# A change to a kernel

A Trainium2 kernel in raw Bass. Each change is traced through the code before it is run; then its result is given, and at the end why.

## The inputs

From the reference program:

~~~python
D_MODEL = 1024
BATCH = 1
SEQ = 1024
DEPTH = 1
D_MIX = D_MODEL
C_CONV = D_MIX // 4
C_POOL = D_MIX // 4
C_ATTN = D_MIX - C_CONV - C_POOL
DIFF_HEADS = 4
DIFF_HEAD_DIM = C_ATTN // (2 * DIFF_HEADS)
CONV_WIDTH = 31
POOL_WINDOWS = (2, 4, 8, 16)
POOL_GROUP = C_POOL // len(POOL_WINDOWS)
N_IN = 2 * C_CONV + C_POOL + 3 * C_ATTN
N_EXPERT_GROUPS = 4
EXPERTS_PER_GROUP = 4
N_EXPERTS = N_EXPERT_GROUPS * EXPERTS_PER_GROUP
D_EXPERT = D_MODEL // 4
MOE_TOP_K = 2
ATTN_BLOCK = 128
NORM_EPS = 1e-6
DEPTH_2 = 2
PLE_DIM = 256
EPS = 1e-6
MLA_HEADS = 4
MLA_Q_RANK = 384
MLA_KV_RANK = 256
MLA_NOPE = 128
MLA_ROPE = 64
MLA_V = 128
MLA_WIDTH = MLA_HEADS * MLA_V
ROPE_THETA = 10000.0
Q_BLOCK = 128
GLA_HEADS = 4
GLA_DK = 64
GLA_DV = 128
GLA_WIDTH = GLA_HEADS * GLA_DV
GLA_GATE_RANK = 16
GLA_TAU = 16.0
GLA_CHUNK = 64
D_MIX_2 = MLA_WIDTH + GLA_WIDTH
D_IN = sum(IN_SPLITS)
_drawn_inputs = setup_inputs
def setup_inputs(seed=0):
    out = dict(first_inputs(seed))
    for name, value in second_inputs(seed + 1).items():
        if name != "x":
            out[name + "_2"] = value
    return out
def setup_inputs(seed=0):
    import zlib
    import numpy as np
    out = dict(_drawn_inputs(seed))
    spreads = {}
    factors = {'conv_b': 3.333,
     'conv_ln_g': 4.686,
     'conv_ln_b': 5.549,
     'conv_pw_b': 3.004,
     'pool_scale': 4.021,
     'q_norm_g': 4.034,
     'k_norm_g': 3.552,
     'attn_sub_norm_g': 2.822,
     'router_g_b': 7.978,
     'router_e_b': 8.0,
     'ln_mix_2': 3.304,
     'mla_q_norm_2': 8.0,
     'mla_kv_norm_2': 8.0,
     'gla_b_gate_fwd_2': 4.463,
     'gla_b_gate_bwd_2': 4.271,
     'gla_out_norm_2': 6.697,
     'ple_norm_2': 8.0,
     'final_norm_2': 2.791}
    for name, (base, spread) in spreads.items():
        noise = np.random.default_rng([zlib.crc32(name.encode()), seed]).standard_normal(out[name].shape)
        drawn = base * np.exp(spread * noise) if base else spread * noise
        out[name] = __import__('jax').numpy.asarray(drawn.astype(out[name].dtype))
    for name, factor in factors.items():
        out[name] = (out[name] * factor).astype(out[name].dtype)
    return out
~~~

## The kernel

This version passes the check below. Parts that the changes do not touch are left out, as marked.

~~~python
from contextlib import ExitStack
import numpy as np
import concourse.bass as bass
from concourse import mybir
F32 = mybir.dt.float32
F32R = mybir.dt.float32r
I32 = mybir.dt.int32
U32 = mybir.dt.uint32
ALU = mybir.AluOpType
ACT = mybir.ActivationFunctionType
AX = mybir.AxisListType
ds = bass.ds
P = 128
S = 1024
D = 1024
NT = S // P
KD = D // P
HALF = 512
# ... lines 19 to 37 left out
V_AG, V_FG, V_CB, V_LG, V_LB, V_PB, V_PS, V_QG, V_KG, V_SG, V_CW = 0, 8, 16, 18, 20, 22, 24, 26, 27, 28, 29
NV1 = V_CW + 2 * TAPS
L_MIX, L_PLE, L_QN, L_KVN, L_GB, L_GO = 0, 8, 16, 19, 21, 25
# ... lines 41 to 60 left out
    def link(self, ins):
        self.n += 1
        ins.then_inc(self.semaphore, 1)
        self.eng.wait_ge(self.semaphore, self.base + self.n)
def settle(eng, semaphore):
    eng.sem_inc(semaphore, 1)
def accumulate(pe, o, pairs):
    last = len(pairs) - 1
    for i, (l, r) in enumerate(pairs):
        mm = pe.matmul(o, l, r, start=(i == 0), stop=(i == last))
    return mm
def accumulate_split(pe, o, parts, before=None):
    last = len(parts) - 1
    for i, (lh, ll, rh, rl) in enumerate(parts):
        if before is not None:
            before(i)
        pe.matmul(o, lh, rh, start=(i == 0), stop=False)
        pe.matmul(o, lh, rl, start=False, stop=False)
        mm = pe.matmul(o, ll, rh, start=False, stop=(i == last))
    return mm
def program(nc, A, out):
    ctx = ExitStack()
    with ctx:
        def sb(name, shape, dt=F32):
            return ctx.enter_context(nc.sbuf_tensor(name, shape, dt))
        def sem(name):
            return ctx.enter_context(nc.semaphore(name))
# ... lines 88 to 90 left out
        H = sb("H", [P, NT, D])
        HT = sb("HT", [P, KD, S])
        MIX = sb("MIX", [P, KD, S])
        WF = sb("WF", [P, 4, KD, P])
        WT = sb("WT", [P, 2, KD, HALF])
        X = sb("X", [P, 10240])
        xn = sb("xn", [P, 2, D])
        assert nc.sbuf_base == big + 4 * (3 * KD * S + 4 * KD * P + 2 * KD * HALF + 10240 + 2 * D)
        row = 4 * KD * S
        HTr = nc.alloc_sbuf_tensor_at("HT_hi", [P, KD, S], F32R, offset=big + row)
        MIXr = nc.alloc_sbuf_tensor_at("MIX_lo", [P, KD, S], F32R, offset=big + 2 * row)
        WTr = nc.alloc_sbuf_tensor_at("WT_lo", [P, 2, KD, HALF], F32R, offset=big + 3 * row + 4 * 4 * KD * P)
        X_at = big + 3 * row + 4 * 4 * KD * P + 4 * 2 * KD * HALF
        WF_at, WT_at = big + 3 * row, big + 3 * row + 4 * 4 * KD * P
        WFr = nc.alloc_sbuf_tensor_at("WF_lo", [P, 4, KD, P], F32R, offset=WF_at)
        wb_hi = nc.alloc_sbuf_tensor_at("WB_hi", [P, 3, KD, P], F32R, offset=X_at)
        wc_hi = [nc.alloc_sbuf_tensor_at("WQ_hi", [P, KD, HALF], F32R, offset=X_at + 4 * 4 * S),
                 nc.alloc_sbuf_tensor_at("WK_hi", [P, KD, HALF], F32R, offset=WF_at), WTr[:, 1, :, :]]
# ... lines 109 to 114 stand in the diff
        ident = sb("ident", [P, P])
        ones = sb("ones", [P, P])
        vec1 = sb("vec1", [P, NV1])
# ... lines 118 to 125 left out
        rope_w = sb("rope", [P, S + PADP])
        rope = rope_w[:, 0:S]
# ... lines 128 to 132 left out
        ps = ctx.enter_context(nc.psum_tensor("ps", [P, 8, HALF], F32))
        psf = ps[:, :, :].rearrange("p b n -> p (b n)")
        def bank(b, n=HALF, at=0):
            return ps[:, b, at:at + n]
        def quads(b):
            return ps[:, b, :].rearrange("p (c n) -> p c n", n=P)
        xn_dram = nc.dram_tensor("xn_dram", (S, D), F32).ap()
        h_dram = nc.dram_tensor("h_dram", (S, D), F32).ap()
# ... lines 141 to 145 left out
        WTf = WT[:, :, :, :].rearrange("p s k n -> p (s k n)")
# ... lines 147 to 231 left out
        Hlo = Hr[:, :, :, :].rearrange("p t k n -> p t (k n)")
        kr_hi, kr_lo = Hlo[:, 3, :], Hlo[:, 7, :]
        gv = [slot(WFf, 2), slot(WFf, 3)]
        lrz = xn[:, 1, :]
        reset = shared[:, 0:S]
        mask_f, mask_b = shared[:, S:S + P], shared[:, S + P:S + 2 * P]
        y_tok = [[slot(X, t) for t in range(NT)], [slot(WTf, t) for t in range(NT)]]
        c_q = [slot(X, i) for i in range(3)]
        c_kv = [slot(X, 3), slot(X, 4)]
        kr = slot(X, 5)
# ... lines 242 to 251 stand in the diff
        sgp = slot(WFf, 0).rearrange("p (b n) -> p b n", b=2)
        fgain = rope[:, :]
        krr = slot(X, 8)
        kr0 = xn[64:P, 1, :]
        pos_i = X[:, 7 * S:8 * S].bitcast(I32)
        ang, turns = slot(X, 8), slot(X, 9)
        UNITS = [("kl", 0, C_KR, 96)]
# ... lines 259 to 263 left out
        UNITS += [("ga", i, C_GA + i * P, P) for i in range(4)]
# ... lines 265 to 268 left out
        W_LAYER = [sum(W_DMAS[s::2]) for s in range(2)]
        FILLS = [("p", 0, j) for j in range(8)]
        STEPS = 4 * NT + 2
# ... lines 272 to 279 stand in the diff
        const_in, ag_in, idready = sem("const_in"), sem("ag_in"), sem("idready")
        n_ss, n_rs, n_xn = sem("n_ss"), sem("n_rs"), sem("n_xn")
        n_tp, n_ht = sem("n_tp"), sem("n_ht")
# ... lines 283 to 286 left out
        c_red, c_rs, c_qn, c_tp, c_tev = (sem(n) for n in ("c_red", "c_rs", "c_qn", "c_tp", "c_tev"))
# ... lines 288 to 296 left out
        wo_w, wo_ready, wo_evac = sems("wo_w", 2), sem("wo_ready"), sem("wo_evac")
# ... lines 298 to 309 left out
        v2_in, vl_ready, row_in, rope_set = (
            sem(n) for n in ("v2_in", "vl_ready", "row_in", "rope_set"))
        z_ready, lz_ready, hz_ready, wg_in, kr_done = (sem(n) for n in ("z_ready", "lz_ready", "hz_ready", "wg_in", "kr_done"))
# ... lines 313 to 318 stand in the diff
        for h in range(4):
            more = h < 3
# ... lines 321 to 327 left out
        l_ms, l_r, l_c = sem("l_ms"), sem("l_r"), sem("l_c")
        wh_ready, wl_ready, mx_hi, mx_lo = sem("wh_ready"), sem("wl_ready"), sem("mx_hi"), sem("mx_lo")
        uw, f_ready, f_evac = sems("uw", 2), sem("f_ready"), sems("f_evac", 2)
        a_s, a_neg, a_e, a_p, a_t, a_tev = sem("a_s"), sem("a_neg"), sem("a_e"), sem("a_p"), sems("a_t", 2), sems("a_tev", 2)
        p_in, p_tp, p_ev, pg_ready, pg_sg, pg_evac = sem("p_in"), sem("p_tp"), sem("p_ev"), sem("pg_ready"), sem("pg_sg"), sem("pg_evac")
        f_out, out_st = sem("f_out"), sem("out_st")
        settled = sem("settled")
        block = ctx.enter_context(nc.Block())
        def nt_act(act, N, t, ready, stored=None, squares=None, scale=True):
            if t < NT:
# ... lines 338 to 342 left out
                act.activation(xn[:, t % 2, :] if squares is None else squares, H[:, t, :], ACT.Square, accum_out=ss[:, t:t + 1]).then_inc(n_ss, 1)
            if t >= 1 and scale:
# ... lines 345 to 348 left out
                act.activation(xn[:, (t - 1) % 2, :], H[:, t - 1, :], ACT.Copy, scale=rs[:, t - 1:t]).then_inc(n_xn, 1)
# ... lines 350 to 365 left out
        def nt_dve(dve, N, t, gain, to=HT):
# ... lines 367 to 407 left out
        def o_hi(act, n, k):
            if k == 0:
                act.wait_ge(wo_w[n], 16)
# ... lines 411 to 415 left out
        def mix1_hi(act, t):
            ts = slice(t * P, (t + 1) * P)
            act.activation(HTr[:, :, ts], MIX[:, :, ts], ACT.Copy).then_inc(mx_hi, 1)
        def mix1_lo(dve, t):
            dve.wait_ge(mx_hi, NT + t + 1)
            ts = slice(t * P, (t + 1) * P)
            dve.tensor_tensor(MIXr[:, :, ts], MIX[:, :, ts], HTr[:, :, ts].bitcast(F32), ALU.subtract).then_inc(mx_lo, 1)
# ... lines 423 to 437 left out
                layer(L)
        def unit_evac(L, u, half):
# ... lines 440 to 445 stand in the diff
        def _(sp):
            for p in range(2):
                sp.sem_inc(xn_st[p], 16)
            for t in range(NT):
                sp.dma_start(H[:, t, :], A["x"][0, t * P:(t + 1) * P, :]).then_inc(x_in[t], 16)
            def vec(dst, src):
                sp.dma_start(dst, src).then_inc(const_in, 16)
            for u in range(6):
                c, kind = u // 3, u % 3
                if u == 3:
                    with nc.allow_non_contiguous_dma(reason="gains and biases, one value a partition"):
# ... lines 457 to 468 left out
                        for g in range(4):
                            r = slice(64 * (g % 2), 64 * (g % 2) + 64)
                            sp.dma_start(pwb[r, g // 2, r], A["pool_w"][0, g]).then_inc(pw_in, 16)
# ... lines 472 to 474 left out
                sp.dma_start(WF[:, kind, :, :], A["w_in"][0, :, c0:c0 + P].rearrange("(k p) c -> p k c", p=P)).then_inc(b_w[kind], 16)
# ... lines 476 to 539 left out
            for t in range(NT):
                for k in range(2):
                    sp.dma_start(y_tok[k][t], y_dram[k * S + t * P:k * S + (t + 1) * P, :]).then_inc(x_in[t], 16)
            def layer(L):
                win = A["w_in_2"][ds(L, 1)].rearrange("a (k p) c -> p (a k) c", p=P)
                def up_weights(h):
                    s = h % 2
                    wq = A["w_uq_2"][ds(L, 1)].rearrange("a (k p) c -> p (a k) c", p=P)
                    sp.dma_start(uq[s][:, :, 0:192], wq[:, :, h * 192:h * 192 + 192]).then_inc(uw[s], 16)
                    sp.dma_start(uq[s][:, :, 192:224], wq[:, :, h * 192 + 160:h * 192 + 192]).then_inc(uw[s], 16)
                    sp.dma_start(uq[s][:, :, 224:256], wq[:, :, h * 192 + 128:h * 192 + 160]).then_inc(uw[s], 16)
                    sp.dma_start(ukv[s], A["w_ukv_2"][ds(L, 1), :, h * 256:h * 256 + 256].rearrange("a (k p) c -> p (a k) c", p=P)).then_inc(uw[s], 16)
                for u, (kind, i, c0, n) in enumerate(UNITS):
# ... lines 553 to 555 left out
                    if u == 1:
                        for t in range(NT):
                            sp.wait_ge(h_in, L * NT + (t + 1))
                            settle(sp, settled)
                            sp.dma_start(h_dram[t * P:(t + 1) * P, :], H[:, t, :]).then_inc(h_st[2 * t // NT], 16)
                        sp.wait_ge(h_in, L * NT + NT)
                        settle(sp, settled)
                    if (kind, i) == ("ga", 0):
                        up_weights(0)
                    if kind == "kl":
                        for to, c, m in ((0, C_KR, 64), (64, C_LR, 32)):
                            sp.dma_start(WF[:, 1 - u % 2, :, to:to + m], win[:, :, c:c + m]).then_inc(u_w[u % 2], 16)
                    else:
                        sp.dma_start(WF[:, 1 - u % 2, :, 0:n], win[:, :, c0:c0 + n]).then_inc(u_w[u % 2], 16)
                    if u == 1:
                        sp.wait_ge(z_ready, L * 5 + 1)
# ... lines 572 to 592 stand in the diff
                    sp.wait_ge(wo_ready, L * 2 * NT + (n + 3) * NT)
                    sp.dma_start(WT[:, n, :, :], A["w_ple_gate_2"][ds(L, 1), :, n * HALF:(n + 1) * HALF]
                                 .rearrange("a (k p) c -> p (a k) c", p=P)).then_inc(wo_w[n], 16)
            layers(sp, layer)
            sp.dma_start(fgain, A["final_norm_2"].rearrange("(a d) -> a d", a=1).to_broadcast([P, D])).then_inc(row_in, 16)
            for t in range(NT):
                sp.wait_ge(f_out, t + 1)
                sp.dma_start(out[0, t * P:(t + 1) * P, :], HT[:, t, :]).then_inc(out_st, 16)
            sp.wait_ge(out_st, 16 * NT)
        @block.gpsimd
        def _(pool):
# ... lines 604 to 613 left out
            pool.affine_select(out=shared[:, 0:S], in_=shared[:, 0:S], pattern=[[-1, S]], compare_op=ALU.is_ge, fill=NEG,
                               base=S - P, channel_multiplier=1).then_inc(idready, 1)
            nt_pool(pool, chain, 0, scale=True)
            for n in range(2 * NT):
                pool.wait_ge(c_red, n + 1)
                if n >= 2:
                    pool.wait_ge(c_qn, n - 1)
                chain.link(pool.tensor_scalar(qsum[:, n % 2, :], qsum[:, n % 2, :], 1.0 / DH, EPS, ALU.mult, ALU.add))
                pool.tensor_tensor(qrs[:, n % 2, :], qsum[:, n % 2, :], mhalf[:, :], ALU.pow).then_inc(c_rs, 1)
            pool.wait_ge(p_ready, 4)
            W0 = S + PADP
            for c in range(2):
# ... lines 626 to 633 left out
                for lo, ww in ((0, wA), (64, wB)):
# ... lines 635 to 639 left out
                    last = pool.tensor_tensor(pp[r, 2 * PADP:W0], ww[r, 2 * PADP:W0], pp[r, 2 * PADP:W0], ALU.subtract)
# ... lines 641 to 703 left out
            def scatter(i, o):
# ... lines 705 to 711 left out
                pool.indirect_dma_start(out=y_dram[:, :], out_offset=bass.IndirectOffsetOnAxis(ap=dst_of[:, p, 0:1].bitcast(U32), axis=0),
                                        in_=yb[:, p, :], in_offset=None, bounds_check=2 * S - 1, oob_is_err=False).then_inc(m_sc[p], 16)
# ... lines 714 to 724 left out
            def layer(L):
                hc = Chain(pool, pool_chain, L * 2 * NT + base)
                pool.wait_ge(h_in, L * NT + NT)
                pool.tensor_copy(vl[:, :], vec2[:, ds(L, 1), :].rearrange("p a n -> p (a n)")).then_inc(vl_ready, 1)
                def unit_lo(u):
# ... lines 730 to 732 left out
                    pool.tensor_tensor(WFr[:, w, :, 0:n], WF[:, w, :, 0:n], wu_hi[:, w, :, 0:n].bitcast(F32), ALU.subtract).then_inc(ul_ready, 1)
                unit_lo(0)
                pool.memset(wgs, 0.0)
                pool.memset(WT[:, 0, :, :], 0.0).then_inc(z_ready, 1)
                pool.wait_ge(n_tp, L * 2 * NT + (3 * NT + 2))
                settle(pool, settled)
# ... lines 739 to 741 left out
                settle(pool, settled)
                pool.memset(MIX[:, 0:4, :], 0.0).then_inc(z_ready, 1)
                for u in range(2, 16):
                    unit_lo(u)
                pool.wait_ge(kr_done, L + 1)
# ... lines 747 to 759 stand in the diff
            layers(pool, layer)
        @block.scalar
        def _(act):
            with nc.allow_non_contiguous_dma(reason="a gain, one value a partition"):
                act.dma_start(vec1[:, V_AG:V_AG + 8], A["attn_norm_g"][0].rearrange("(c p) -> p c", p=P)).then_inc(ag_in, 16)
            for t in range(NT):
                nt_act(act, 0, t, lambda t: (x_in[t], 16), squares=psf[:, 6 * HALF:8 * HALF], scale=False)
# ... lines 767 to 776 left out
            for c in range(2):
# ... lines 778 to 785 left out
                for half in range(2):
                    n = 6 * c + 4 + half
                    act.wait_ge(b_ready, n + 1)
                    act.activation(p_pad[:, c, PADP + half * HALF:PADP + (half + 1) * HALF], bank(n % 2), ACT.Copy).then_inc(b_evac[n % 2], 1)
# ... lines 790 to 906 left out
            PER = 4 * 2 + 4 + 2
# ... lines 908 to 915 left out
            def layer(L):
                hc = Chain(act, act_chain, L * PER)
                def unit_hi(u):
                    w, n = 1 - u % 2, UNITS[u][3]
                    act.wait_ge(u_w[u % 2], L * 16 * W_LAYER[u % 2] + 16 * W_SOFAR[u])
                    act.activation(wu_hi[:, w, :, 0:n], WF[:, w, :, 0:n], ACT.Copy).then_inc(uh_ready, 1)
# ... lines 922 to 928 left out
                def evac(kind, i, between=None):
                    u = UI[(kind, i)]
                    for half in range(2):
                        hs = slice(half * HALF, (half + 1) * HALF)
                        act.wait_ge(u_ready, L * 2 * NU + 2 * u + half + 1)
                        if kind == "kl":
                            for to, at, m in ((0, 0, 64), (64, 32, 32), (96, 0, 32)):
                                act.activation(krr[to:to + m, hs], ps[at:at + m, half, :], ACT.Copy)
                            act.wait_ge(lz_ready, L + 1)
                            o = act.activation(lrz[0:32, hs], ps[64:96, half, :], ACT.Copy)
                        if kind in ("gq", "gk"):
                            if i == 1:
                                act.wait_ge(*gla(L, "q", 1))
                            dup, scale = (q_dup, 64 ** -0.5) if kind == "gq" else (k_dup, 1.0)
                            for h in range(2):
                                for r in range(2):
                                    o = act.activation(dup[h][64 * r:64 * r + 64, hs], ps[64 * h:64 * h + 64, half, :], ACT.Copy, scale=scale)
                        if kind == "gv":
                            o = act.activation(gv[i % 2][:, hs], bank(half), ACT.Copy)
                        if kind == "gg":
                            o = act.activation(MIX[:, 4 + i, hs], bank(half), ACT.Silu)
                        if kind == "ga":
                            o = act.activation(MIX[:, i, hs], bank(half), ACT.Silu)
                        if kind in ("cq", "ckv"):
# ... lines 953 to 959 stand in the diff
                            act.activation(to[i][:, hs], bank(half), ACT.Copy)
                            o = act.activation(sq[i][:, hs], bank(half), ACT.Square)
                        o.then_inc(u_evac[half], 1)
                        if 1 <= u < NU - 1 and half == 0:
                            unit_hi(u + 1)
                        if half == 0 and between is not None:
                            between()
                    if kind == "gv":
                        for half in range(2):
                            act.wait_ge(v_tp, L * 8 + (2 * i + half + 1))
                            act.activation(gv[i % 2][:, half * HALF:(half + 1) * HALF], bank(half), ACT.Copy).then_inc(v_ev, 1)
                def gate(h):
# ... lines 972 to 974 left out
                    for half in range(2):
                        hs, bias = slice(half * HALF, (half + 1) * HALF), vl[:, L_GB + h:L_GB + h + 1]
# ... lines 977 to 1009 left out
                def inv_rms(to, b, width, done):
# ... lines 1011 to 1013 left out
                    act.activation(to, to, ACT.Exp, scale=-0.5).then_inc(done, 1)
# ... lines 1015 to 1024 left out
                for h in range(4):
# ... lines 1026 to 1030 left out
                    evac(*under[h][1])
# ... lines 1032 to 1034 left out
                    evac(*under[h][2], between=lambda: rms(h))
                evac("ckv", 1)
                act.wait_ge(l_ms, L * 2 + 1)
                inv_rms(r_q, 2, 384, l_r)
# ... lines 1039 to 1059 stand in the diff
                        act.wait_ge(wo_w[n], L * 32 + (32 + 16 * (i // 2)))
                    act.activation(w_hi[n][:, k, :], WT[:, n, k, :], ACT.Copy).then_inc(wh_ready, 1)
                def mix_hi(t):
                    ts = slice(t * P, (t + 1) * P)
# ... lines 1064 to 1069 stand in the diff
                        act.wait_ge(a_neg, L * 4 * NT + g + 1)
                        if g >= 2:
                            act.wait_ge(a_t[1], L * 4 * NT + g - 1)
                        act.activation(xn[:, g % 2, :], psf[:, (2 + 2 * (g % 2)) * HALF:(4 + 2 * (g % 2)) * HALF], ACT.Exp, scale=MLA_SCALE,
                                       bias=sm[:, g % 2, 1:2], accum_out=sm[:, g % 2, 2:3]).then_inc(a_e, 1)
# ... lines 1075 to 1089 stand in the diff
                act.wait_ge(f_evac[fv % 2], fill_evac(L, fv))
                act.wait_ge(f_ready, L * NF + NF)
                for t in range(3):
                    mix_hi(t)
                for u in range(NT):
# ... lines 1095 to 1097 left out
                for b in range(4):
                    act.wait_ge(p_tp, L * 4 + b + 1)
                    act.activation(pT[:, b // 2, (b % 2) * HALF:(b % 2 + 1) * HALF], bank(2 + b), ACT.Copy).then_inc(p_ev, 1)
# ... lines 1101 to 1130 left out
        def _(pe):
# ... lines 1132 to 1135 left out
            for u in range(6):
                pe.wait_ge(wl_ready, u + 1)
                for half in range(2):
                    n, hs = 2 * u + half, slice(half * HALF, (half + 1) * HALF)
# ... lines 1140 to 1187 left out
            for g in range(NB + 5):
                if g < NB:
# ... lines 1190 to 1193 left out
                    for m in range(2):
                        if g >= 1:
                            pe.wait_ge(s_max, 2 * g + m - 1)
                        for j in range((W + HALF - 1) // HALF):
                            w = min(HALF, W - j * HALF)
                            mm = pe.matmul(bank(2 * m + j, w), qz[h % 2][m][:, b * P:(b + 1) * P], kT[:, h, j * HALF:j * HALF + w], start=True, stop=True)
# ... lines 1200 to 1259 left out
            def gate_up(i, o, ks):
# ... lines 1261 to 1265 left out
                for k in ks:
                    mm = pe.matmul(bank(2 + p), hgT[:, p, k, :], WT[:, p, k, :], start=(k == 0), stop=(k == KD - 1))
# ... lines 1268 to 1275 left out
            def down(i, o):
# ... lines 1277 to 1280 left out
                for n in range(2):
                    mm = accumulate(pe, bank(6 + n), [(actT[:, p, k, :], wd[:, p, k, n * HALF:(n + 1) * HALF]) for k in range(2)])
# ... lines 1283 to 1298 left out
            def layer(L):
                def unit(kind, i, between=None):
# ... lines 1301 to 1306 left out
                    for half in range(2):
# ... lines 1308 to 1312 left out
                        m, hs = UNITS[u][3], slice(half * HALF, (half + 1) * HALF)
                        mm = accumulate_split(pe, ps[0:m, half, :].rearrange("p (t n) -> p t n", t=4),
# ... lines 1315 to 1319 left out
                    if kind == "gv":
                        for half in range(2):
                            pe.wait_ge(u_evac[half], unit_evac(L, u, half))
                            for t in range(4):
                                at = (4 * half + t) * P
                                tp = pe.transpose(bank(half, P, t * P), gv[i % 2][:, at:at + P], ident[:, :])
                            tp.then_inc(v_tp, 1)
                def gates(h):
# ... lines 1328 to 1334 left out
                    for half in range(2):
                        mm = pe.matmul(bank(2 + half), wgs[:, h, :], lrz[:, half * HALF:(half + 1) * HALF], start=True, stop=True)
                    mm.then_inc(g_pe, 1)
                def inner(h):
# ... lines 1339 to 1341 left out
                    for d, kk in enumerate((kf, kb)):
                        for t in range(NT):
                            mm = pe.matmul(bank(2 + 2 * d + t // 4, P, (t % 4) * P), kk[:, t * P:(t + 1) * P], q_in[:, t * P:(t + 1) * P], start=True, stop=True)
# ... lines 1345 to 1350 left out
                def states(h):
# ... lines 1352 to 1354 left out
                    for c in range(NCH):
                        t = c // 2
                        mm = pe.matmul(bank(2 + c // 4, P, (c % 4) * P), (ks_even, ks_odd)[c % 2][:, t * P:(t + 1) * P], gv[h % 2][:, t * P:(t + 1) * P], start=True, stop=True)
                    mm.then_inc(g_pe, 1)
                def outputs(h):
                    pe.wait_ge(*gla(L, "st", h))
                    for t in range(NT):
                        ts = slice(t * P, (t + 1) * P)
                        mm = accumulate(pe, bank(6 + t // 4, P, (t % 4) * P), [(gv[h % 2][:, ts], Af[:, ts]), (gv[h % 2][:, ts], Ab[:, ts]),
                                                                             (st[:, 2 * t, :], q_even[:, ts]), (st[:, 2 * t + 1, :], q_odd[:, ts])])
                    mm.then_inc(g_pe, 1)
                def squares(h):
                    pe.wait_ge(*gla(L, "sq", h))
                    for half in range(2):
                        mm = pe.matmul(bank(4 + half), ones[:, :], sqg[:, half * HALF:(half + 1) * HALF], start=True, stop=True)
# ... lines 1370 to 1392 left out
                for half in range(2):
                    accumulate(pe, bank(6 + half), [(ones[:, :], q[:, half * HALF:(half + 1) * HALF]) for q in sq_kv])
                pe.drain().then_inc(l_ms, 1)
                for i in range(1, 4):
                    unit("ga", i)
                for half in range(2):
                    pe.wait_ge(u_evac[half], unit_evac(L, NU - 1, half))
                def fill(f):
                    kind, h, j = FILLS[f]
                    pe.wait_ge(f_evac[f % 2], L * (NF // 2) + f // 2 + 1)
                    o = bank(f % 2)
# ... lines 1404 to 1413 stand in the diff
                            for t in range(4):
                                ts = slice((4 * (j % 2) + t) * P, (4 * (j % 2) + t + 1) * P)
# ... lines 1416 to 1433 stand in the diff
                    if g < 4 * NT:
                        h, b, s = g // NT, g % NT, 4 * (g // NT % 2)
                        if b == 0:
                            for j in (4, 5):
                                fv = FI[("p", h, j)]
                                pe.wait_ge(f_evac[fv % 2], fill_evac(L, fv))
                        if g >= 2:
                            pe.wait_ge(a_e, L * 4 * NT + g - 1)
# ... lines 1442 to 1454 stand in the diff
                        q = g - 1
                        pe.wait_ge(a_p, L * 4 * NT + q + 1)
                        for half in range(2):
                            if q >= 1:
                                pe.wait_ge(a_tev[half], L * 4 * NT + q)
                            for k in range(4):
                                tp = pe.transpose(bank(6 + half, P, k * P), xn[:, q % 2, (4 * half + k) * P:(4 * half + k + 1) * P], ident[:, :])
                            tp.then_inc(a_t[half], 1)
                assert f == NF
                for i in range(2):
                    pe.wait_ge(f_evac[i], L * (NF // 2) + NF // 2 + 1)
                for n in range(2):
                    pe.wait_ge(wl_ready, L * 4 * KD + W_1 + (n + 1) * KD)
                    for t in range(NT):
# ... lines 1469 to 1472 left out
                        accumulate_split(pe, bank(u % 2), [(HTr[:, k, ts], MIXr[:, k, ts], w_hi[n][:, k, :], WTr[:, n, k, :]) for k in range(KD)]).then_inc(wo_ready, 1)
# ... lines 1474 to 1502 left out
        def _(dve):
# ... lines 1504 to 1554 left out
            for n in range(2 * NT + 2):
# ... lines 1556 to 1574 left out
                if n >= 2:
                    q = n - 2
                    dve.wait_ge(c_tp, q + 1)
                    to, gc = (qT, V_QG) if q < NT else (kT, V_KG)
# ... lines 1579 to 1581 left out
            for half in range(2):
                hs = slice(half * HALF, (half + 1) * HALF)
# ... lines 1584 to 1587 left out
            for half in range(2):
                hs = slice(half * HALF, (half + 1) * HALF)
# ... lines 1590 to 1764 left out
            PER = 166
            def layer(L):
                hc = Chain(dve, dve_chain, L * (PER or 0) + base)
# ... lines 1768 to 1812 left out
                def causal(h):
                    dve.wait_ge(*gla(L, "a", h))
                    dve.wait_ge(z_ready, L * 5 + 2)
# ... lines 1816 to 1821 left out
                def scan_states(h):
# ... lines 1823 to 1826 left out
                    for c in range(1, NCH):
# ... lines 1828 to 1830 left out
                        if c < NCH - 1:
                            hc.link(o)
                    o.then_inc(g_dve, 1)
                def finish(h):
# ... lines 1835 to 1837 left out
                    for half in range(2):
                        hs = slice(half * HALF, (half + 1) * HALF)
                        o = dve.tensor_tensor(sqg[:, hs], bank(6 + half), sqg[:, hs], ALU.mult)
                    hc.link(o)
# ... lines 1842 to 1849 stand in the diff
                gate(0)
                products(0)
# ... lines 1852 to 1858 left out
                for j, (lat, g0, r) in enumerate(((c_q, L_QN, r_q), (c_kv, L_KVN, r_kv))):
                    dve.wait_ge(l_r, L * 2 + j + 1)
# ... lines 1861 to 1888 stand in the diff
                    dve.wait_ge(wh_ready, L * 4 * KD + W_1 + (i * KD + k + 1))
                    dve.tensor_tensor(WTr[:, n, k, :], WT[:, n, k, :], w_hi[n][:, k, :].bitcast(F32), ALU.subtract).then_inc(wl_ready, 1)
                def mix_lo(j, t):
                    dve.wait_ge(mx_hi, mx_at(L, 1 + j, t))
# ... lines 1893 to 1902 stand in the diff
                for g in range(STEPS):
                    if 1 <= g <= 4 * NT:
                        q = g - 1
                        dve.wait_ge(a_e, L * 4 * NT + q + 1)
                        hc.link(dve.reciprocal(sm[:, q % 2, 3:4], sm[:, q % 2, 2:3]))
                        dve.tensor_scalar(xn[:, q % 2, :], xn[:, q % 2, :], sm[:, q % 2, 3:4], None, ALU.mult).then_inc(a_p, 1)
                    if g < 4 * NT:
                        dve.wait_ge(a_s, L * 4 * NT + g + 1)
                        hc.link(dve.tensor_reduce(sm[:, g % 2, 0:1], psf[:, (2 + 2 * (g % 2)) * HALF:(4 + 2 * (g % 2)) * HALF], AX.X, ALU.max))
                        dve.tensor_scalar(sm[:, g % 2, 1:2], sm[:, g % 2, 0:1], -MLA_SCALE, None, ALU.mult).then_inc(a_neg, 1)
# ... lines 1913 to 1928 stand in the diff
                    mix_lo(0, t)
                for u in range(2 * NT):
# ... lines 1931 to 1933 left out
                    if n == 0:
                        dve.wait_ge(x_in[t], L * 16 + 80)
                    dve.wait_ge(wo_ready, L * 2 * NT + (2 * NT + u + 1))
                    hh = H[:, t, n * HALF:(n + 1) * HALF]
# ... lines 1938 to 1976 left out
def kernel(**inputs):
# ... lines 1978 to 1980 left out
    arrays, A = {}, {}
    for name, a in list(inputs.items()) + [("kc", shape_constants())]:
        a = np.ascontiguousarray(a)
        arrays["in_" + name] = a
        A[name] = nc.dram_tensor("in_" + name, a.shape, mybir.dt.from_np(a.dtype), kind="ExternalInput").ap()
# ... lines 1986 to 1988 left out
~~~

## The check

Each version is built for the chip and then run in the instruction-level simulator with its race detector on. The run must end, and the outputs must be finite and agree with the reference within bounds. A version can fail by a data race, a semaphore race, a deadlock, NaN or inf, wrong values, a read of memory that it has not written, or a refusal by the build. The simulator fills memory that was never written with NaN and refuses most reads of bytes that still belong to an earlier tile.

## Change 1, to the kernel above

~~~diff
--- before.py
+++ after.py
@@ -109,6 +109,14 @@
         w_hi = [nc.alloc_sbuf_tensor_at(f"W_hi{i}", [P, KD, HALF], F32R, offset=X_at + 4 * KD * P * i) for i in (0, 6)]
         wu_hi = nc.alloc_sbuf_tensor_at("WU_hi", [P, 2, KD, P], F32R, offset=X_at + 4 * 9 * S)
         Hr = nc.alloc_sbuf_tensor_at("H_lo", [P, NT, KD, P], F32R, offset=big)
+        cq_hi = nc.alloc_sbuf_tensor_at("CQ_hi", [P, 3, S], F32R, offset=WT_at)
+        cq_lo = nc.alloc_sbuf_tensor_at("CQ_lo", [P, 3, S], F32R, offset=X_at)
+        uq_hi = [nc.alloc_sbuf_tensor_at("UQa_hi", [P, 3, 2 * P], F32R, offset=WF_at + 4 * 3328),
+                 nc.alloc_sbuf_tensor_at("UQb_hi", [P, 3, 2 * P], F32R, offset=X_at + 4 * 5 * S)]
+        uq_lo = [nc.alloc_sbuf_tensor_at("UQa_lo", [P, 3, 2 * P], F32R, offset=WF_at + 4 * 2048),
+                 nc.alloc_sbuf_tensor_at("UQb_lo", [P, 3, 2 * P], F32R, offset=WF_at)]
+        PTr = [nc.alloc_sbuf_tensor_at("PTa", [P, 2, KD, 2 * P], F32R, offset=WT_at + 4 * 4 * S),
+               nc.alloc_sbuf_tensor_at("PTb", [P, 2, KD, 2 * P], F32R, offset=X_at + 4 * 6 * S)]
         w1_hi = [nc.alloc_sbuf_tensor_at("W1a_hi", [P, KD, HALF], F32R, offset=X_at), None]
         w1_hi[1] = (nc.alloc_sbuf_tensor_at("W1b_hi", [P, 6, HALF], F32R, offset=WF_at + 4 * KD * P),
                     nc.alloc_sbuf_tensor_at("W1c_hi", [P, 2, HALF], F32R, offset=X_at + 4 * 5 * S))
@@ -242,10 +250,10 @@
         sq_q = [slot(X, 6), slot(X, 7), slot(WTf, 0)]
         sq_kv = [xn[:, 1, :], slot(X, 8)]
         r_q, r_kv = slot(WTf, 4), slot(X, 6)
-        PT = [WTf[:, 4 * S:8 * S].rearrange("p (k q) -> p k q", k=KD), X[:, 6 * S:10 * S].rearrange("p (k q) -> p k q", k=KD)]
         uq = [WFf[:, o:o + 768].rearrange("p (k n) -> p k n", k=3) for o in (2048, 0)]
         ukv = [WFf[:, o + 768:o + 1280].rearrange("p (k n) -> p k n", k=2) for o in (2048, 0)]
         rtmp = WFf[0:64, 1280:1792]
+        rot = WTf[0:64, 3 * S:3 * S + HALF]
         p_tok = slot(WFf, 0, 2).rearrange("p (t c) -> p t c", t=NT)
         wpp = slot(WFf, 2, 2).rearrange("p (c n) -> p c n", c=2)
         pT = slot(X, 4, 2).rearrange("p (c t) -> p c t", c=2)
@@ -272,8 +280,8 @@
         for g in range(STEPS):
             if g // NT + 1 < 4 and g < 4 * NT:
                 FILLS.append(("p", g // NT + 1, g % NT))
-            if g >= 5 and (g - 2) % 4 == 3:
-                FILLS.append(("v", (g - 2) // 4, 0))
+            if g >= 3 and g % 2 == 1:
+                FILLS.append(("v", (g - 3) // 2, 0))
         NF = len(FILLS)
         FI = {f: i for i, f in enumerate(FILLS)}
         x_in = sems("x_in", NT)
@@ -313,6 +321,8 @@
         uh_ready, ul_ready = sem("uh_ready"), sem("ul_ready")
         v_tp, v_ev = sem("v_tp"), sem("v_ev")
         h_st, fh_ready = sems("h_st", 2), sem("fh_ready")
+        C_DONE = 2 * NT
+        cqh_ready, cql_ready, uqh_ready, uql_ready, pt_hi = c_red, c_rs, c_qn, c_tp, c_tev
         u_w, u_ready, u_evac = sems("u_w", 2), sem("u_ready"), sems("u_evac", 2)
         g_pe, g_act, g_dve = sem("g_pe"), sem("g_act"), sem("g_dve")
         GLA_STEPS = {g_pe: [("z", 0)], g_act: [("t", 0), ("e", 0)], g_dve: [("d", 0), ("k", 0), ("q", 0)]}
@@ -440,6 +450,9 @@
             return L * NU + (u + 2)
         def mx_at(L, j, t):
             return L * 3 * NT + (2 * NT + j * NT + t + 1)
+        FH_AT = {0: 0, 1: 1, 4: 2, 5: 3, 6: 4, 7: 5}
+        def fill_hi(L, h, j):
+            return L * 4 * len(FH_AT) + h * len(FH_AT) + FH_AT[j] + 1
         def fill_evac(L, f):
             return L * (NF // 2) + (f // 2 + 2)
         @block.sync
@@ -572,21 +585,23 @@
                         for r, name in ((0, "gla_w_gate_fwd_2"), (1, "gla_w_gate_bwd_2")):
                             sp.dma_start(wgs[16 * r:16 * r + 16, :, 64 * r:64 * r + 64],
                                          A[name][ds(L, 1)].rearrange("a r (h d) -> r (a h) d", h=4)).then_inc(wg_in, 16)
-                sp.dma_start(WT[:, 0, :, :], A["w_out_2"][ds(L, 1), :, 0:HALF].rearrange("a (k p) c -> p (a k) c", p=P)).then_inc(wo_w[0], 16)
                 sp.wait_ge(u_ready, L * 2 * NU + 2 * NU)
                 up_weights(1)
                 for h in (2, 3):
                     sp.wait_ge(f_ready, L * NF + FI[("p", h - 2, 7)] + 1)
                     up_weights(h)
-                sp.wait_ge(f_ready, L * NF + FI[("v", 6, 0)] + 1)
+                sp.wait_ge(f_ready, L * NF + FI[("p", 3, 7)] + 1)
+                sp.dma_start(WT[:, 0, :, :], A["w_out_2"][ds(L, 1), :, 0:HALF].rearrange("a (k p) c -> p (a k) c", p=P)).then_inc(wo_w[0], 16)
+                sp.wait_ge(f_ready, L * NF + FI[("v", 14, 0)] + 1)
                 sp.dma_start(WT[:, 1, :, :], A["w_out_2"][ds(L, 1), :, HALF:D].rearrange("a (k p) c -> p (a k) c", p=P)).then_inc(wo_w[1], 16)
                 sp.wait_ge(a_s, L * 4 * NT + 4 * NT)
                 for half in range(2):
                     sp.wait_ge(h_st[half], L * 64 + 64)
                 settle(sp, settled)
-                for t in range(NT):
+                for t in (0, 1, 2, 3, 4, 6, 7):
                     sp.dma_start(H[:, t, :], h_dram[t * P:(t + 1) * P, :]).then_inc(x_in[t], 16)
                 sp.wait_ge(f_ready, L * NF + NF)
+                sp.dma_start(H[:, 5, :], h_dram[5 * P:6 * P, :]).then_inc(x_in[5], 16)
                 sp.dma_start(p_tok, A["p_2"][ds(L, 1), 0].rearrange("a (t p) c -> p (a t) c", p=P)).then_inc(p_in, 16)
                 sp.dma_start(wpp, A["w_ple_proj_2"][ds(L, 1)].rearrange("a (k p) c -> p (a k) c", p=P)).then_inc(p_in, 16)
                 for n in range(2):
@@ -747,13 +762,17 @@
                 pool.wait_ge(*gla(L, "kt", 3))
                 pool.wait_ge(ul_ready, L * NU + 16)
                 settle(pool, settled)
-                pool.memset(kr[64:P, :], 0.0).then_inc(z_ready, 1)
+                pool.tensor_copy(kr[64:P, :], kr0).then_inc(z_ready, 1)
                 pool.wait_ge(z_ready, L * 5 + 3)
                 settle(pool, settled)
                 pool.tensor_copy(kr[0:64, :], kr0).then_inc(hz_ready, 1)
-                pool.wait_ge(hz_ready, L * 2 + 1)
+                pool.wait_ge(hz_ready, L + 1)
                 for u in range(16, NU):
                     unit_lo(u)
+                for h in range(4):
+                    pool.wait_ge(uqh_ready, C_DONE + L * 4 + h + 1)
+                    settle(pool, settled)
+                    pool.tensor_tensor(uq_lo[h % 2][:, :, :], uq[h % 2], uq_hi[h % 2][:, :, :].bitcast(F32), ALU.subtract).then_inc(uql_ready, 1)
                 nt_pool(pool, hc, L * 2 + 3)
                 nt_pool(pool, hc, L * 2 + 4)
                 assert hc.n == 2 * NT
@@ -953,7 +972,7 @@
                             if (kind, i) == ("cq", 0):
                                 act.wait_ge(*gla(L, "q", 3))
                             if (kind, i) == ("ckv", 0):
-                                act.wait_ge(hz_ready, L * 2 + 1)
+                                act.wait_ge(hz_ready, L + 1)
                             if (kind, i) == ("ckv", 1):
                                 act.wait_ge(*gla(L, "done", 3))
                             to, sq = (c_q, sq_q) if kind == "cq" else (c_kv, sq_kv)
@@ -1039,21 +1058,24 @@
                 evac("ga", 0)
                 act.wait_ge(l_ms, L * 2 + 2)
                 inv_rms(r_kv, 6, 256, l_r)
+                def latent_hi(i):
+                    act.wait_ge(l_c, L * 2 + 1)
+                    act.activation(cq_hi[:, i, :], c_q[i], ACT.Copy).then_inc(cqh_ready, 1)
+                def up_hi(h):
+                    act.wait_ge(uw[h % 2], L * 128 + 64 * (h // 2) + 64)
+                    act.activation(uq_hi[h % 2][:, :, :], uq[h % 2], ACT.Copy).then_inc(uqh_ready, 1)
+                up_hi(0)
                 for i in range(1, 4):
-                    evac("ga", i)
+                    evac("ga", i, between=lambda: latent_hi(i - 1))
                 act.activation(kr_hi, kr, ACT.Copy).then_inc(z_ready, 1)
-                for s in (1, 5):
-                    o = act.activation(HTr[64:P, s, :], kr[64:P, :], ACT.Copy)
-                o.then_inc(hz_ready, 1)
                 assert hc.n == PER, hc.n
                 def fill(f):
                     kind, h, j = FILLS[f]
                     if kind != "p" or j in (2, 3):
                         return
                     act.wait_ge(f_ready, L * NF + f + 1)
-                    at = (0, 0, None, None, 2, 2, 3, 3)[j]
-                    to = (HT if at == 3 else HTr)[:, 4 * (h % 2) + at, (j % 2) * HALF:(j % 2 + 1) * HALF]
-                    act.activation(to, bank(f % 2), ACT.Copy).then_inc(f_evac[f % 2] if at == 3 else fh_ready, 1)
+                    to = HTr[:, 4 * (h % 2) + (0, 0, None, None, 2, 2, 3, 3)[j], (j % 2) * HALF:(j % 2 + 1) * HALF]
+                    act.activation(to, bank(f % 2), ACT.Copy).then_inc(fh_ready, 1)
                 def weights_hi(i, k):
                     n = i % 2
                     if k == 0:
@@ -1064,6 +1086,9 @@
                     act.activation(HTr[:, :, ts], MIX[:, :, ts], ACT.Copy).then_inc(mx_hi, 1)
                 for f in range(8):
                     fill(f)
+                    if f == 5:
+                        act.wait_ge(z_ready, L * 5 + 5)
+                        up_hi(1)
                 f = 8
                 for g in range(STEPS):
                     if g < 4 * NT:
@@ -1075,15 +1100,18 @@
                     if g < 3 * NT:
                         fill(f)
                         f += 1
-                    if g >= 5 and (g - 2) % 4 == 3:
+                    if g >= 3 and g % 2 == 1:
                         f += 1
                     if 1 <= g <= 4 * NT:
                         q = g - 1
-                        G = q // 4
-                        act.wait_ge(a_t[1], L * 4 * NT + q + 1)
-                        if G >= 2 and q % 4 == 0:
+                        G = q // 2
+                        if G >= 2 and q % 2 == 0:
                             act.wait_ge(f_ready, L * NF + FI[("v", G - 2, 0)] + 1)
-                        act.activation(PT[G % 2][:, 4:8, (q % 4) * P:(q % 4 + 1) * P], quads(7), ACT.Copy).then_inc(a_tev[1], 1)
+                        for i in range(2):
+                            act.wait_ge(a_t[i], L * 4 * NT + q + 1)
+                            act.activation(PTr[G % 2][:, 0, 4 * i:4 * i + 4, (q % 2) * P:(q % 2 + 1) * P], quads(6 + i), ACT.Copy).then_inc(pt_hi, 1)
+                    if g in (4, 12):
+                        up_hi(g // 8 + 2)
                     if g >= STEPS - KD:
                         weights_hi(0, g - (STEPS - KD))
                 fv = FI[("v", 7, 0)]
@@ -1404,10 +1432,11 @@
                     if kind == "p":
                         s, hs = h % 2, slice((j % 2) * HALF, (j % 2 + 1) * HALF)
                         if j == 0:
+                            pe.wait_ge(uql_ready, C_DONE + L * 4 + h + 1)
                             pe.wait_ge(uw[s], L * 128 + 64 * (h // 2) + 64)
                         if j < 4:
-                            c = (j // 2) * P
-                            mm = accumulate(pe, o, [(uq[s][:, k, c:c + P], c_q[k][:, hs]) for k in range(3)])
+                            cs = slice((j // 2) * P, (j // 2 + 1) * P)
+                            mm = accumulate_split(pe, o, [(uq_hi[s][:, k, cs], uq_lo[s][:, k, cs], cq_hi[:, k, hs], cq_lo[:, k, hs]) for k in range(3)])
                         elif j < 6:
                             mm = accumulate(pe, o, [(ukv[s][:, k, 0:P], c_kv[k][:, hs]) for k in range(2)])
                         else:
@@ -1416,18 +1445,20 @@
                                 mm = accumulate(pe, bank(f % 2, P, t * P), [(c_kv[k][:, ts], ukv[s][:, k, P:2 * P]) for k in range(2)])
                     else:
                         G = h
-                        hd = G // 2
+                        hd = G // 4
                         for i in range(2):
-                            pe.wait_ge(a_tev[i], L * 4 * NT + 4 * G + 4)
+                            pe.wait_ge(a_tev[i], L * 4 * NT + 2 * G + 2)
                             fv = FI[("p", hd, 6 + i)]
                             if fv % 2 != f % 2:
                                 pe.wait_ge(f_evac[fv % 2], fill_evac(L, fv))
-                        mm = accumulate(pe, o, [(HT[:, 4 * (hd % 2) + 3, k * P:(k + 1) * P], PT[G % 2][:, k, :]) for k in range(KD)])
+                        s = 4 * (hd % 2)
+                        mm = accumulate_split(pe, bank(f % 2, 2 * P), [(HTr[:, s + 3, k * P:(k + 1) * P], Hlo[:, s + 1, k * P:(k + 1) * P], PTr[G % 2][:, 0, k, :], PTr[G % 2][:, 1, k, :])
+                                                                       for k in range(KD)])
                     mm.then_inc(f_ready, 1)
                 pe.wait_ge(l_c, L * 2 + 2)
+                pe.wait_ge(cql_ready, C_DONE + L * 3 + 3)
                 for f in range(8):
                     fill(f)
-                pe.wait_ge(hz_ready, L * 2 + 2)
                 pe.wait_ge(z_ready, L * 5 + 5)
                 f = 8
                 for g in range(STEPS):
@@ -1442,13 +1473,17 @@
                         for half in range(2):
                             hs = slice(half * HALF, (half + 1) * HALF)
                             qs = slice(b * P, (b + 1) * P)
-                            mm = accumulate_split(pe, bank(2 + 2 * (g % 2) + half), [(HTr[:, s, qs], Hlo[:, s, qs], HTr[:, s + 2, hs], Hlo[:, s + 2, hs]),
-                                                                                     (HTr[:, s + 1, qs], Hlo[:, s + 1, qs], kr_hi[:, hs], kr_lo[:, hs])])
+                            o = bank(2 + 2 * (g % 2) + half)
+                            pe.matmul(o, HTr[:, s, qs], HTr[:, s + 2, hs], start=True, stop=False)
+                            pe.matmul(o, HTr[:, s, qs], Hlo[:, s + 2, hs], start=False, stop=False)
+                            pe.matmul(o, Hlo[:, s, qs], HTr[:, s + 2, hs], start=False, stop=False)
+                            pe.matmul(o, HTr[:, s + 1, qs], kr_hi[:, hs], start=False, stop=False)
+                            mm = pe.matmul(o, HTr[:, s + 1, qs], kr_lo[:, hs], start=False, stop=True)
                         mm.then_inc(a_s, 1)
                     if g < 3 * NT:
                         fill(f)
                         f += 1
-                    if g >= 5 and (g - 2) % 4 == 3:
+                    if g >= 3 and g % 2 == 1:
                         fill(f)
                         f += 1
                     if 1 <= g <= 4 * NT:
@@ -1842,8 +1877,8 @@
                     dve.scalar_tensor_tensor(out=MIX[:, 4 + h, :], in0=sqg, scalar=vl[:, L_GO:L_GO + 1], in1=MIX[:, 4 + h, :], op0=ALU.mult, op1=ALU.mult).then_inc(g_dve, 1)
                 def rotate(to, src, hs, tmp):
                     dve.tensor_tensor(tmp, src[64:P, :], rope[64:P, hs], ALU.mult)
-                    hc.link(dve.tensor_tensor(to[0:64, hs], src[0:64, :], rope[0:64, hs], ALU.mult))
-                    return dve.tensor_tensor(to[0:64, hs], to[0:64, hs], tmp, ALU.add)
+                    hc.link(dve.tensor_tensor(to, src[0:64, :], rope[0:64, hs], ALU.mult))
+                    return dve.tensor_tensor(to, to, tmp, ALU.add)
                 for half in range(2):
                     dve.wait_ge(u_evac[half], unit_evac(L, 0, half))
                 rotate(kr0, krr, slice(0, S), q_in[64:P, :]).then_inc(kr_done, 1)
@@ -1861,28 +1896,29 @@
                     for i, c in enumerate(lat):
                         o = dve.scalar_tensor_tensor(out=c, in0=c, scalar=vl[:, g0 + i:g0 + i + 1], in1=r, op0=ALU.mult, op1=ALU.mult)
                     o.then_inc(l_c, 1)
+                for i in range(3):
+                    dve.wait_ge(cqh_ready, C_DONE + L * 3 + i + 1)
+                    dve.tensor_tensor(cq_lo[:, i, :], c_q[i], cq_hi[:, i, :].bitcast(F32), ALU.subtract).then_inc(cql_ready, 1)
                 def fill(f):
                     kind, h, j = FILLS[f]
-                    if kind == "p" and j >= 6:
-                        return
                     dve.wait_ge(f_ready, L * NF + f + 1)
                     s, hs = 4 * (h % 2), slice((j % 2) * HALF, (j % 2 + 1) * HALF)
                     if kind == "p" and j not in (2, 3):
-                        s += 0 if j < 2 else 2
-                        dve.wait_ge(fh_ready, L * 16 + (4 * h + (j if j < 2 else j - 2) + 1))
-                        dve.tensor_tensor(Hlo[:, s, hs], bank(f % 2), HTr[:, s, hs].bitcast(F32), ALU.subtract).then_inc(f_evac[f % 2], 1)
+                        hi, lo = ((0, 0), None, (2, 2), (3, 1))[j // 2]
+                        dve.wait_ge(fh_ready, fill_hi(L, h, j))
+                        dve.tensor_tensor(Hlo[:, s + lo, hs], bank(f % 2), HTr[:, s + hi, hs].bitcast(F32), ALU.subtract).then_inc(f_evac[f % 2], 1)
                         return
                     if kind == "p":
                         if (h, j) != (0, 2):
                             fv = FI[("p", h, 2) if j == 3 else ("p", h - 1, 3)]
                             dve.wait_ge(f_evac[fv % 2], fill_evac(L, fv))
                         s += 1
-                        hc.link(rotate(H[:, s, :], ps[:, f % 2, :], hs, rtmp))
-                        hc.link(dve.tensor_copy(HTr[0:64, s, hs], H[0:64, s, hs]))
-                        o = dve.tensor_tensor(Hlo[0:64, s, hs], H[0:64, s, hs], HTr[0:64, s, hs].bitcast(F32), ALU.subtract)
+                        hc.link(rotate(rot, ps[:, f % 2, :], hs, rtmp))
+                        hc.link(dve.tensor_copy(HTr[0:64, s, hs], rot))
+                        o = dve.tensor_tensor(HTr[64:P, s, hs], rot, HTr[0:64, s, hs].bitcast(F32), ALU.subtract)
                     else:
-                        mm = MIX[:, h // 2, (h % 2) * HALF:(h % 2 + 1) * HALF]
-                        o = dve.tensor_tensor(mm, bank(f % 2), mm, ALU.mult)
+                        mm = MIX[:, h // 4, (h % 4) * 2 * P:(h % 4 + 1) * 2 * P]
+                        o = dve.tensor_tensor(mm, bank(f % 2, 2 * P), mm, ALU.mult)
                     o.then_inc(f_evac[f % 2], 1)
                 def weights_lo(i, k):
                     n = i % 2
@@ -1893,10 +1929,7 @@
                     ts = slice(t * P, (t + 1) * P)
                     dve.tensor_tensor(MIXr[:, :, ts], MIX[:, :, ts], HTr[:, :, ts].bitcast(F32), ALU.subtract).then_inc(mx_lo, 1)
                 dve.wait_ge(z_ready, L * 5 + 4)
-                dve.tensor_tensor(kr_lo, kr, kr_hi.bitcast(F32), ALU.subtract)
-                for s in (1, 5):
-                    o = dve.tensor_copy(Hlo[64:P, s, :], kr[64:P, :])
-                o.then_inc(z_ready, 1)
+                dve.tensor_tensor(kr_lo, kr, kr_hi.bitcast(F32), ALU.subtract).then_inc(z_ready, 1)
                 for f in range(8):
                     fill(f)
                 f = 8
@@ -1913,16 +1946,16 @@
                     if g < 3 * NT:
                         fill(f)
                         f += 1
-                    if g >= 5 and (g - 2) % 4 == 3:
+                    if g >= 3 and g % 2 == 1:
                         fill(f)
                         f += 1
                     if 1 <= g <= 4 * NT:
                         q = g - 1
-                        G = q // 4
-                        dve.wait_ge(a_t[0], L * 4 * NT + q + 1)
-                        if G >= 2 and q % 4 == 0:
-                            dve.wait_ge(f_ready, L * NF + FI[("v", G - 2, 0)] + 1)
-                        dve.tensor_copy(PT[G % 2][:, 0:4, (q % 4) * P:(q % 4 + 1) * P], quads(6)).then_inc(a_tev[0], 1)
+                        G = q // 2
+                        for i in range(2):
+                            to = PTr[G % 2][:, :, 4 * i:4 * i + 4, (q % 2) * P:(q % 2 + 1) * P]
+                            dve.wait_ge(pt_hi, C_DONE + L * 8 * NT + 2 * q + i + 1)
+                            dve.tensor_tensor(to[:, 1, :, :], quads(6 + i), to[:, 0, :, :].bitcast(F32), ALU.subtract).then_inc(a_tev[i], 1)
                     if g >= STEPS - KD:
                         weights_lo(0, g - (STEPS - KD))
                 for t in range(2):
~~~

### Trace

1. Hunks in order.
- Allocs: `cq_hi` in WT slots 0-2, `cq_lo` in X 0-2, `uq_hi` at WF 3328 and X slot 5, `uq_lo` over `uq`, `PTr` in WT 4-7 and X 6-9.
- `PT` is removed and `rot` added at WT slot 3, partitions 0-63.
- FILLS: sixteen "v" fills of 256 columns replace eight of 512.
- `c_red`, `c_rs`, `c_qn`, `c_tp`, `c_tev` get second names and the base `C_DONE`.
- `FH_AT`/`fill_hi`: six `fh_ready` counts a head.
- SP: WT loads move, and H[5] is reloaded last.
- Pool: `kr[64:P]` becomes a copy of `kr0`; `uq_lo` is added; `hz_ready` drops to one a layer.
- ACT: `latent_hi`, `up_hi`, hi fills for j=6,7, both P transposes.
- PE: split matmuls for q, v and logits.
- DVE: `cq_lo`, `rot`, V lo, P lo, 256-column MIX products.

2. Space. `uq_hi[0]` covers WF 3328..4096, after `ukv[0]` at 2816..3328. `uq_lo[0]` is 2048..2816 and `uq_lo[1]` 0..768, exactly their `uq` sources, so Pool works elementwise in place. `rtmp` 1280..1792 is clear. `PTr` is 2*8*256 = 4096 floats, four slots. `rot` ends before slot 4. All fit.

3. Are the second uses of `cq_hi` and `uq_hi` ordered? Slot 0 was `sq_q[2]`. ACT waits `l_c >= 2L+1`, which follows `l_r`, which follows PE's `l_ms`. `uq_hi[1]` overwrites `kr`; `up_hi(1)` waits `z_ready, L*5+5`, the DVE `kr_lo` increment, and ACT has itself read `kr` earlier. `up_hi(2)` at g=4 waits on a load gated by f_ready of (p,0,7); `up_hi(3)` at g=12 on one gated by (p,1,7), which PE reaches at g=7. Both close.

4. Counts. cqh and cql take 3 a layer, uqh and uql 4, `pt_hi` 2*32 = 64 = 8*NT. The printed waits match. Whether `c_qn` and `c_tev` end exactly at 16 depends partly on left-out lines. `z_ready` still gets five: WT memset, MIX memset, `kr` copy, `kr_hi`, `kr_lo`. Printed `hz_ready` waits are all `L + 1`.

5. Logits. `kr` now holds `kr0` in both partition halves; HTr slot s+1 holds rope hi in 0-63 and rope lo in 64-127. Two matmuls with `kr_hi` and `kr_lo` give all four products. In `HTr[64:P, s, hs]` both SBUF inputs start at partition 0, so the quadrant rule on the Trainium skill's VectorE page is kept. `rot` and `rtmp` reuse is covered by the retained `f_evac` waits on (h,2) and (h-1,3).

6. Fill order. NF = 32+16 = 48. v_G sits at g=2G+3: v0 has index 12, v7 index 33, v10 index 42, then v11..v15 are 43..47. At g=3, v0 waits `a_tev >= 2`, meaning q=1, produced by DVE at step 2 from transposes at PE step 2. At g=33, v15 waits 32, meaning q=31, transposed at g=32. No cycle appears. PTr reuse at q=2G waits v_{G-2}, issued at g=2G-1, before g=2G+1. DVE's lo write follows through `pt_hi`.

7. PSUM. ACT reads bank 6, increments `pt_hi`, and DVE reads bank 6 only after that. ACT may then be on bank 7, a different bank. PE rewrites after `a_tev`. For p fills with a hi part, DVE waits `fill_hi`; head 1, j=7 gives 6+5+1 = 12, which matches ACT's twelfth increment.

8. V lo. It uses Hlo slots 1 and 5, while `kr_hi`/`kr_lo` use 3 and 7. Head 0's last v (G=3) is at g=9, and head 2's j=6 at g=14, so PE has read first. Head 3's Hlo[5] is read by v15, so H[5] is reloaded after `f_ready L*NF+NF`. The others wait for all of `a_s`: PE's last logits at g=31, after v11 at g=25, the last reader of Hlo[1].

9. WT loads. WT[:,0] waits for (p,3,7) at g=23. `rot` was last used by (p,3,3) at g=19, followed by v8; (p,3,4) has the same parity and waits for that evacuation. WT[:,1] covers `PTr[0]` and waits for v14, its last reader. `weights_hi(0, k)` starts at g=26, after f_ready allows the load. This closes.

10. After the steps, is MIX complete when ACT reads it? DVE writes `MIX[:, h // 4, (h % 4) * 2 * P:(h % 4 + 1) * 2 * P]`. So v12 writes MIX[3] 0..256, v13 256..512, v14 512..768, v15 768..1024. ACT reads `MIX[:, :, ts]` in `mix_hi(t)`, preceded by `fv = FI[("v", 7, 0)]`, `act.wait_ge(f_evac[fv % 2], fill_evac(L, fv))` and `act.wait_ge(f_ready, L * NF + NF)`. That first line was not changed. In the old list v7 was the last fill. Now fv=33 and the wait is `f_evac[1] >= 24L+18`, whereas v15's evacuation is `f_evac[1] = 24L+25`.

11. What does `f_ready = NF` still imply? It comes from PE's v15 matmul. PE waited there for the evacuation of f=45 (v13), and had waited for v12 before v14. It also waited `a_tev >= 32`, DVE's step-32 work, which follows v14's product at DVE step 31 in a FIFO engine. So columns 0..768 are ordered, and `mix_hi(0)` to `mix_hi(2)`, columns 0..384, are safe.

12. Columns 768..1024 are written by DVE only after f_ready reaches NF, the same event that releases ACT. `mix_hi(6)` and `mix_hi(7)` read them. `mix_hi` has no wait in its body; `weights_hi` waits only on `wo_w`, and the WT[:,1] load hangs on v14's f_ready rather than on any v15 evacuation. No printed increment after v15's product is awaited by ACT before those reads. The body of `for u in range(NT)` (1095-1097) is left out; a wait there on something DVE does later, or on `wo_ready`, would order it. The removed protection was an explicit wait for the last evacuation.

13. Other consumers of v15: PE waits both `f_evac[i], L * (NF // 2) + NF // 2 + 1`, value 24L+25, before the output projection, and on DVE `mix_lo(0, 6)` and `mix_lo(0, 7)` come behind waits on `wo_ready`, which PE increments only after those two waits. Only ACT lacks it.

14. Weighing: buffers, counts and step order close on the printed lines. The one opening is ACT's stale `("v", 7, 0)` wait, letting `mix_hi(6)` and `mix_hi(7)` read MIX[3] unordered with DVE's v15 product. In time the read probably comes later than the write, so values would look right, but a race detector judges ordering. The forecast is a data race, with reserve for the three unseen lines.

Verdict before the run: it fails with a data race (chance of passing: 36 in 100).

### Result

The version failed with a data race.

~~~text
RaceCondition: Single-core race (core 0)
READ(MIX) without proper synchronization with prior op WRITE(MIX) which is DVE instruction #1277, but this READ is only synchronized with DVE instructions through #1275.
Prior Instruction I-14652 : DVE TensorTensor wait:S[f_ready]>=R[DVE_tmp_14649] out=[dt.float32@MIX_set+3840:[[8192, 128], [1, 256]]] in=[dt.float32@ps_set+512:[[4096, 128], [1, 256]], dt.float32@MIX_set+3840:[[8192, 128], [1, 256]]] op=AluOpType.mult  update:S[f_evac1]++1
Current Instruction I-4095 : ACT Activation out=[dt.float32r@HT_hi_49_set+768:[[8192, 128], [1024, 8], [1, 128]]] in=[dt.float32@MIX_set+768:[[8192, 128], [1024, 8], [1, 128]], 0, 1, 0] func=ActivationFunctionType.Copy  update:S[mx_hi]++1
~~~

## Trying a fix

Steps 10 to 12 found this. The DVE write at MIX_set+3840, 256 columns wide, is v15's product; the ACT read at MIX_set+768 is `mix_hi(6)`. `fv = FI[("v", 7, 0)]` must name ("v", 15, 0), turning the `f_evac[1]` wait from 24L+18 into 24L+25.

~~~diff
--- before.py
+++ after.py
@@ -1115,5 +1115,5 @@
                     if g >= STEPS - KD:
                         weights_hi(0, g - (STEPS - KD))
-                fv = FI[("v", 7, 0)]
+                fv = FI[("v", 15, 0)]
                 act.wait_ge(f_evac[fv % 2], fill_evac(L, fv))
                 act.wait_ge(f_ready, L * NF + NF)
~~~

Fill v15 has index 47, so ACT waits for 24L+25 on `f_evac[1]`, the increment on the product itself; v14 precedes it on DVE. No cycle arises: DVE reaches v15 at g=33 needing only ACT work issued before this wait, and `mix_lo` comes later. PE already uses the same count. The remaining risk is a fault hidden in the rest of the layer or the second layer, where the shared semaphores are used again. Chance of passing: 86 in 100.

The patched version passed the check.

The run confirms that the v15 wait closes the race, and the simulator's check reports no second fault; the patched version was not run on a chip. The patch cures the fault and keeps all of the change. It asks for a little more order than those reads need: `mix_hi(0)` to `mix_hi(2)` read columns already ordered, yet now wait for v15's product too. A wait just before `mix_hi(6)` would also serve, but its call is likely in left-out lines.

## Why change 1 failed

The rule that decides the case is that a semaphore on PE's matmul orders ACT behind that matmul and behind what PE had waited for before it, not behind DVE's later use of its result. It comes from the code and the message, and the Trainium skill's architecture page agrees: engines run in parallel and only semaphores order them. Before the change v7 was the last fill, so the same line covered every MIX product. On a chip ACT could copy unmultiplied MIX values; whether timing would show it is not run.

The trace in hindsight. Step 10 decided it, by comparing the unchanged wait with the new list. Steps 11 and 12 bounded the exposure: columns 0..768 are ordered, and `mix_hi(6)` is the first unordered read. Step 12 left open whether the left-out body of `for u in range(NT)` orders the read; the message settles that nothing does before `mix_hi(6)`. Step 4's doubt about the ends of `c_qn` and `c_tev` rested on left-out lines; the patched version, with those counts unchanged, supports them in the simulator. Step 14's "the read probably comes later than the write" is a guess on timing that no run on a chip shows; in the simulated run the message names the write as prior and the read as current.

To carry over. When a change multiplies or reorders the entries of a work list, recheck every wait that names the last entry by a literal index. A wait on the producing matmul does not cover the other engine's evacuation of its result.
